# Weight staging buffers for the split-precision GEMMs: low half kept in the raw tile, slot counts rebalanced, smaller DMA scratch

A Trainium2 kernel in Tile, reviewed for correctness before it was run.

## The reference

~~~python
import jax
import jax.numpy as jnp
from jax import lax
import numpy as np
D_MODEL = 2048
BATCH = 1
SEQ = 512
DEPTH = 2
MIX_WIDTH = 2048
CONV_WIDTH = 1024
CONV_KERNEL = 31
MOBA_HEADS = 8
MOBA_HEAD_DIM = 128
MOBA_WIDTH = MOBA_HEADS * MOBA_HEAD_DIM
MOBA_BLOCK = 256
MOBA_TOPK = 3
MOBA_QCHUNK = 32
EVEN_IN = 3 * CONV_WIDTH + 4 * MOBA_WIDTH
DSA_HEADS = 16
DSA_HEAD_DIM = 128
DSA_WIDTH = DSA_HEADS * DSA_HEAD_DIM
Q_LORA = 512
KV_LORA = 256
IDX_HEADS = 16
IDX_DIM = 64
DSA_TOPK_MAX = 256
DSA_QCHUNK = 128
ODD_IN = Q_LORA + KV_LORA + IDX_DIM + IDX_HEADS + DSA_WIDTH
N_EVEN = (DEPTH + 1) // 2
N_ODD = DEPTH // 2
EPS = 1e-6
kernel_name = 'hybrid_conformer_moba_dsa_block'
def _rmsnorm(x, g):
    xf = x.astype(jnp.float32)
    y = xf * lax.rsqrt(jnp.mean(xf * xf, axis=-1, keepdims=True) + EPS)
    return (y * g.astype(jnp.float32)).astype(x.dtype)
def _layernorm(x, g, b):
    xf = x.astype(jnp.float32)
    mu = jnp.mean(xf, axis=-1, keepdims=True)
    xc = xf - mu
    y = xc * lax.rsqrt(jnp.mean(xc * xc, axis=-1, keepdims=True) + EPS)
    return (y * g.astype(jnp.float32) + b.astype(jnp.float32)).astype(x.dtype)
def _split_cols(z, sizes):
    out = []
    off = 0
    for s in sizes:
        out.append(z[..., off:off + s])
        off += s
    return out
def _conformer_conv(a_val, a_gt, w_dw, b_dw, ln_g, ln_b, w_pw, b_pw):
    u = a_val * jax.nn.sigmoid(a_gt)
    y = lax.conv_general_dilated(
        u, w_dw[:, None, :], window_strides=(1,), padding=[(CONV_KERNEL - 1, 0)],
        dimension_numbers=('NWC', 'WIO', 'NWC'), feature_group_count=CONV_WIDTH) + b_dw
    y = jax.nn.silu(_layernorm(y, ln_g, ln_b))
    return y @ w_pw + b_pw
def _moba_attention(q, k, v):
    b, t, h, dh = q.shape
    nb = -(-t // MOBA_BLOCK)
    pad = nb * MOBA_BLOCK - t
    q = q.transpose(0, 2, 1, 3)
    k = jnp.pad(k.transpose(0, 2, 1, 3), ((0, 0), (0, 0), (0, pad), (0, 0)))
    v = jnp.pad(v.transpose(0, 2, 1, 3), ((0, 0), (0, 0), (0, pad), (0, 0)))
    kb = k.reshape(b, h, nb, MOBA_BLOCK, dh)
    vb = v.reshape(b, h, nb, MOBA_BLOCK, dh)
    n_sel = min(MOBA_TOPK, nb - 1)
    scale = dh ** -0.5
    sel = None
    if n_sel > 0:
        k_mean = jnp.mean(kb, axis=3)
        gate = jnp.einsum('bhtd,bhnd->bhtn', q, k_mean)
        cur = jnp.arange(t) // MOBA_BLOCK
        fully_past = jnp.arange(nb)[None, :] < cur[:, None]
        gate = jnp.where(fully_past, gate, -jnp.inf)
        sel = lax.top_k(gate, n_sel)[1]
    bi = jnp.arange(b)[:, None, None, None]
    hi = jnp.arange(h)[None, :, None, None]
    def chunk(c):
        t0 = c * MOBA_QCHUNK
        blk = t0 // MOBA_BLOCK
        qc = lax.dynamic_slice_in_dim(q, t0, MOBA_QCHUNK, axis=2)
        k_own = lax.dynamic_index_in_dim(kb, blk, axis=2, keepdims=False)
        v_own = lax.dynamic_index_in_dim(vb, blk, axis=2, keepdims=False)
        qpos = t0 + jnp.arange(MOBA_QCHUNK)
        kpos = blk * MOBA_BLOCK + jnp.arange(MOBA_BLOCK)
        s_own = jnp.einsum('bhqd,bhsd->bhqs', qc, k_own) * scale
        s_own = jnp.where(kpos[None, :] <= qpos[:, None], s_own, -jnp.inf)
        if n_sel == 0:
            p = jax.nn.softmax(s_own.astype(jnp.float32), axis=-1).astype(v.dtype)
            return jnp.einsum('bhqs,bhsd->bhqd', p, v_own)
        sel_c = lax.dynamic_slice_in_dim(sel, t0, MOBA_QCHUNK, axis=2)
        k_sel = kb[bi, hi, sel_c]
        v_sel = vb[bi, hi, sel_c]
        s_past = jnp.einsum('bhqd,bhqksd->bhqks', qc, k_sel) * scale
        s_past = jnp.where((sel_c < blk)[..., None], s_past, -jnp.inf)
        logits = jnp.concatenate(
            [s_past.reshape(b, h, MOBA_QCHUNK, n_sel * MOBA_BLOCK), s_own], axis=-1)
        p = jax.nn.softmax(logits.astype(jnp.float32), axis=-1).astype(v.dtype)
        p_past = p[..., :n_sel * MOBA_BLOCK].reshape(b, h, MOBA_QCHUNK, n_sel, MOBA_BLOCK)
        p_own = p[..., n_sel * MOBA_BLOCK:]
        return (jnp.einsum('bhqks,bhqksd->bhqd', p_past, v_sel)
                + jnp.einsum('bhqs,bhsd->bhqd', p_own, v_own))
    out = lax.map(chunk, jnp.arange(t // MOBA_QCHUNK))
    return out.transpose(1, 0, 3, 2, 4).reshape(b, t, h * dh)
def _dsa_attention(q_lat, ckv, iq, ik, iw):
    b, t, h, c = q_lat.shape
    k_top = min(DSA_TOPK_MAX, t // 4)
    scale = DSA_HEAD_DIM ** -0.5
    bi = jnp.arange(b)[:, None, None]
    kpos = jnp.arange(t)
    def chunk(ci):
        t0 = ci * DSA_QCHUNK
        qpos = t0 + jnp.arange(DSA_QCHUNK)
        iq_c = lax.dynamic_slice_in_dim(iq, t0, DSA_QCHUNK, axis=1)
        iw_c = lax.dynamic_slice_in_dim(iw, t0, DSA_QCHUNK, axis=1)
        ql_c = lax.dynamic_slice_in_dim(q_lat, t0, DSA_QCHUNK, axis=1)
        idx = jnp.einsum('bqhd,bsd->bqhs', iq_c, ik)
        score = jnp.einsum('bqhs,bqh->bqs', jax.nn.relu(idx), iw_c)
        score = jnp.where(kpos[None, :] <= qpos[:, None], score, -jnp.inf)
        sel = lax.top_k(score, k_top)[1]
        kv = ckv[bi, sel]
        s = jnp.einsum('bqhc,bqkc->bqhk', ql_c, kv) * scale
        s = jnp.where((sel <= qpos[None, :, None])[:, :, None, :], s, -jnp.inf)
        p = jax.nn.softmax(s.astype(jnp.float32), axis=-1).astype(kv.dtype)
        return jnp.einsum('bqhk,bqkc->bqhc', p, kv)
    out = lax.map(chunk, jnp.arange(t // DSA_QCHUNK))
    return out.transpose(1, 0, 2, 3, 4).reshape(b, t, h, c)
def _even_layer(x, norm_g, w_in, b_glu, w_dw, b_dw, ln_g, ln_b, w_pw, b_pw, w_out):
    b, t, _ = x.shape
    z = _rmsnorm(x, norm_g) @ w_in
    a_val, a_gt, a_gate, q, k, v, b_gate = _split_cols(
        z, [CONV_WIDTH, CONV_WIDTH, CONV_WIDTH, MOBA_WIDTH, MOBA_WIDTH, MOBA_WIDTH, MOBA_WIDTH])
    ya = _conformer_conv(a_val + b_glu[:CONV_WIDTH], a_gt + b_glu[CONV_WIDTH:],
                         w_dw, b_dw, ln_g, ln_b, w_pw, b_pw) * jax.nn.silu(a_gate)
    shp = (b, t, MOBA_HEADS, MOBA_HEAD_DIM)
    yb = _moba_attention(q.reshape(shp), k.reshape(shp), v.reshape(shp)) * jax.nn.silu(b_gate)
    return jnp.concatenate([ya, yb], axis=-1) @ w_out
def _odd_layer(x, norm_g, w_in, q_norm, w_qb, kv_norm, w_uk, w_uv, w_iq, ik_g, ik_b, w_out):
    b, t, _ = x.shape
    z = _rmsnorm(x, norm_g) @ w_in
    cq, ckv, ik, iw, gate = _split_cols(z, [Q_LORA, KV_LORA, IDX_DIM, IDX_HEADS, DSA_WIDTH])
    cq = _rmsnorm(cq, q_norm)
    q = (cq @ w_qb).reshape(b, t, DSA_HEADS, DSA_HEAD_DIM)
    q_lat = jnp.einsum('bthd,hdc->bthc', q, w_uk)
    ckv = _rmsnorm(ckv, kv_norm)
    iq = (cq @ w_iq).reshape(b, t, IDX_HEADS, IDX_DIM)
    ik = _layernorm(ik, ik_g, ik_b)
    iw = iw * (IDX_HEADS ** -0.5 * IDX_DIM ** -0.5)
    o_lat = _dsa_attention(q_lat, ckv, iq, ik, iw)
    o = jnp.einsum('bthc,hcd->bthd', o_lat, w_uv).reshape(b, t, DSA_WIDTH)
    return (o * jax.nn.silu(gate)) @ w_out
def setup_inputs(seed: int = 0) -> dict:
    key = jax.random.key(seed)
    ks = jax.random.split(key, 24)
    f32 = jnp.float32
    out_mult = (2.0 * DEPTH) ** -0.5
    def w(k, shape, fan_in, mult=1.0):
        return jax.random.normal(k, shape, f32) * (mult * fan_in ** -0.5)
    def gain(k, shape):
        return 1.0 + 0.02 * jax.random.normal(k, shape, f32)
    def bias(k, shape):
        return 0.02 * jax.random.normal(k, shape, f32)
    return {
        'x': jax.random.normal(ks[0], (BATCH, SEQ, D_MODEL), f32),
        'even_norm': gain(ks[1], (N_EVEN, D_MODEL)),
        'even_w_in': w(ks[2], (N_EVEN, D_MODEL, EVEN_IN), D_MODEL),
        'even_b_glu': bias(ks[3], (N_EVEN, 2 * CONV_WIDTH)),
        'even_w_dw': w(ks[4], (N_EVEN, CONV_KERNEL, CONV_WIDTH), CONV_KERNEL),
        'even_b_dw': bias(ks[5], (N_EVEN, CONV_WIDTH)),
        'even_conv_ln_g': gain(ks[6], (N_EVEN, CONV_WIDTH)),
        'even_conv_ln_b': bias(ks[7], (N_EVEN, CONV_WIDTH)),
        'even_w_pw': w(ks[8], (N_EVEN, CONV_WIDTH, CONV_WIDTH), CONV_WIDTH),
        'even_b_pw': bias(ks[9], (N_EVEN, CONV_WIDTH)),
        'even_w_out': w(ks[10], (N_EVEN, MIX_WIDTH, D_MODEL), MIX_WIDTH, out_mult),
        'odd_norm': gain(ks[11], (N_ODD, D_MODEL)),
        'odd_w_in': w(ks[12], (N_ODD, D_MODEL, ODD_IN), D_MODEL),
        'odd_q_norm': gain(ks[13], (N_ODD, Q_LORA)),
        'odd_w_qb': w(ks[14], (N_ODD, Q_LORA, DSA_WIDTH), Q_LORA),
        'odd_kv_norm': gain(ks[15], (N_ODD, KV_LORA)),
        'odd_w_uk': w(ks[16], (N_ODD, DSA_HEADS, DSA_HEAD_DIM, KV_LORA), DSA_HEAD_DIM),
        'odd_w_uv': w(ks[17], (N_ODD, DSA_HEADS, KV_LORA, DSA_HEAD_DIM), KV_LORA),
        'odd_w_iq': w(ks[18], (N_ODD, Q_LORA, IDX_HEADS * IDX_DIM), Q_LORA),
        'odd_ik_ln_g': gain(ks[19], (N_ODD, IDX_DIM)),
        'odd_ik_ln_b': bias(ks[20], (N_ODD, IDX_DIM)),
        'odd_w_out': w(ks[21], (N_ODD, DSA_WIDTH, D_MODEL), DSA_WIDTH, out_mult),
        'final_norm': gain(ks[22], (D_MODEL,)),
    }
def reference(x, even_norm, even_w_in, even_b_glu, even_w_dw, even_b_dw, even_conv_ln_g,
              even_conv_ln_b, even_w_pw, even_b_pw, even_w_out, odd_norm, odd_w_in, odd_q_norm,
              odd_w_qb, odd_kv_norm, odd_w_uk, odd_w_uv, odd_w_iq, odd_ik_ln_g, odd_ik_ln_b,
              odd_w_out, final_norm):
    for layer in range(DEPTH):
        i = layer // 2
        if layer % 2 == 0:
            x = x + _even_layer(x, even_norm[i], even_w_in[i], even_b_glu[i], even_w_dw[i],
                                even_b_dw[i], even_conv_ln_g[i], even_conv_ln_b[i],
                                even_w_pw[i], even_b_pw[i], even_w_out[i])
        else:
            x = x + _odd_layer(x, odd_norm[i], odd_w_in[i], odd_q_norm[i], odd_w_qb[i],
                               odd_kv_norm[i], odd_w_uk[i], odd_w_uv[i], odd_w_iq[i],
                               odd_ik_ln_g[i], odd_ik_ln_b[i], odd_w_out[i])
    return _rmsnorm(x, final_norm)
_drawn_inputs = setup_inputs
def setup_inputs(seed=0):
    import zlib
    import numpy as np
    out = dict(_drawn_inputs(seed))
    spreads = {}
    factors = {'even_norm': 8.0,
     'even_b_glu': 8.0,
     'even_b_dw': 8.0,
     'even_conv_ln_g': 8.0,
     'even_conv_ln_b': 8.0,
     'even_b_pw': 8.0,
     'odd_norm': 6.607,
     'odd_q_norm': 8.0,
     'odd_kv_norm': 8.0,
     'odd_ik_ln_g': 8.0,
     'odd_ik_ln_b': 8.0,
     'final_norm': 2.824}
    for name, (base, spread) in spreads.items():
        noise = np.random.default_rng([zlib.crc32(name.encode()), seed]).standard_normal(out[name].shape)
        drawn = base * np.exp(spread * noise) if base else spread * noise
        out[name] = jnp.asarray(drawn.astype(out[name].dtype))
    for name, factor in factors.items():
        out[name] = (out[name] * factor).astype(out[name].dtype)
    return out
~~~

## The kernel before

This version passed the check below.

~~~python
from contextlib import ExitStack
import concourse.bass as bass
import concourse.tile as tile
from concourse import mybir
F32 = mybir.dt.float32
F32R = mybir.dt.float32r
I32 = mybir.dt.int32
AF = mybir.ActivationFunctionType
OP = mybir.AluOpType
PSUM = bass.MemoryType.PSUM
DRAM = bass.MemoryType.DRAM
P = 128
T = 512
NT = T // P
DM = 2048
KC = DM // P
CW = 1024
NCW = CW // P
TAPS = 31
HE = 8
HO = 16
HI = 16
DI = 64
KTOP = 128
TKP = 4.0
GI = 4
PIECE = 512
EPS = 1e-6
SCALE = 128.0 ** -0.5
IWS = 1.0 / 32.0
BIG = 3.0e38
OUT = -3.4e38
CUT = -3.3e38
def f32(ap):
    return ap.bitcast(F32)
class Builder:
    def __init__(self, tc, ctx, d, out):
        self.tc = tc
        self.nc = tc.nc
        self.d = d
        self.out = out
        self.t = 30.0
        p = lambda name, **k: ctx.enter_context(tc.tile_pool(name=name, bufs=1, **k))
        self.sb = p("sb")
        self.ps = p("ps", space=PSUM)
        self.dr = p("dr", space=DRAM)
        self.n = 0
        self.marks = []
    def at(self, t):
        self.tc.cur_priority = int(1000 * max(t, 1.0))
    def name(self, s):
        self.n += 1
        return f"{s}_{self.n}"
    BUFS = dict(A1=16, A2=16, G=8, Y=16, T=8, C=8, tmp=4, p=2, wr=4, wh=3, wl=3, u=2, pt=8, row=2, col=24, m8=6)
    def s(self, tag, shape=(P, T), dt=F32):
        return self.sb.tile(list(shape), dt, tag=tag, name=self.name(tag), bufs=self.BUFS[tag])
    PB = dict(g=2, s=2, x=3, o=1)
    def psum(self, tag):
        return self.ps.tile([P, 512], F32, tag="ps" + tag, name=self.name("ps" + tag), bufs=self.PB[tag])
    def const(self, name, shape, dt=F32):
        return self.sb.tile(list(shape), dt, tag="k_" + name, name=name, bufs=1)
    def mm3(self, ps, lh, ll, rh, rl, start, stop, first=False):
        mm = self.nc.tensor.matmul
        if first:
            mm(ps, lh, rh, start=start, stop=False)
            mm(ps, lh, rl, start=False, stop=False)
            return mm(ps, ll, rh, start=False, stop=stop)
        i = mm(ps, lh, rl, start=start, stop=False)
        mm(ps, ll, rh, start=False, stop=False)
        mm(ps, lh, rh, start=False, stop=stop)
        return i
    def split(self, src, th, tl, scale=None):
        nc = self.nc
        if scale is None:
            i = nc.scalar.activation(th, src, AF.Copy)
            nc.vector.tensor_tensor(tl, src, f32(th), op=OP.subtract)
        else:
            i = nc.scalar.activation(th, src, AF.Copy, scale=scale)
            nc.vector.scalar_tensor_tensor(tl, src, scale, f32(th), op0=OP.mult, op1=OP.subtract)
        return getattr(i, "ins", i)
    LEAD = 8.0
    def weights(self, dram, t, tags=("wr", "wh", "wl"), queue=None):
        n = dram.shape[-1]
        self.at(t - self.LEAD)
        raw = self.s(tags[0], (P, PIECE))
        wh = self.s(tags[1], (P, PIECE), F32R)
        wl = self.s(tags[2], (P, PIECE), F32R)
        (queue or self.nc.sync).dma_start(raw[:, :n], dram)
        self.split(raw[:, :n], wh[:, :n], wl[:, :n])
        return wh, wl
    STEP = 0.65
    def gemm(self, dram, xs, m=P, tag="g", n=T):
        nk = len(xs)
        ps = self.psum(tag)
        t0 = self.t
        per = PIECE // P
        cuts = list(range(0, nk, per)) + [nk]
        for k0, k1 in zip(cuts, cuts[1:]):
            nkk = k1 - k0
            wh, wl = self.weights(dram[:, k0 * m:(k0 + nkk) * m], t0 + self.STEP * k0)
            for k in range(nkk):
                self.at(t0 + self.STEP * (k0 + k))
                xh, xl = xs[k0 + k]
                i = self.mm3(ps[:m, :n], wh[:, k * m:(k + 1) * m], wl[:, k * m:(k + 1) * m], xh, xl,
                         k0 + k == 0, k0 + k == nk - 1)
                if k0 + k == 0:
                    self.marks.append((i.ins.name, t0))
        self.t = t0 + self.STEP * nk
        self.at(self.t)
        return ps
    def gemm_pair(self, da, db):
        ps = [self.psum("g"), self.psum("s")]
        t0 = self.t
        cuts = (0, 1, 4, 8, 12, 16)
        for k0, k1 in zip(cuts, cuts[1:]):
            w = [self.weights(dram[:, k0 * P:k1 * P], t0 + 1.3 * k0 if k0 else 9.5, ("C", "T", "pt"),
                              None if k0 else self.nc.scalar) for dram in (da, db)]
            for k in range(k0, k1):
                self.at(t0 + 1.3 * k)
                xh, xl = self.xs[k]
                for i, (wh, wl) in enumerate(w):
                    ws = slice((k - k0) * P, (k - k0 + 1) * P)
                    self.mm3(ps[i], wh[:, ws], wl[:, ws], xh, xl, k == 0, k == KC - 1, first=k < 4)
        self.t = t0 + 22
        return ps
    def colsum(self, src, rows=P, m=P):
        ps = self.psum("o")
        self.nc.tensor.matmul(ps[:m, :], self.ones[:rows, :m], src, start=True, stop=True)
        return ps[:m, :]
    def inv_rms(self, dst, sq, n, rows=P, t=None, cs=range(NT), gap=1.0):
        nc = self.nc
        at = (lambda o: None) if t is None else (lambda o: self.at(t + gap * o))
        at(0)
        sq = sq if isinstance(sq, list) else [sq]
        m = len(cs)
        ps = self.psum("o")
        for i, c in enumerate(cs):
            for j, a in enumerate(sq):
                nc.tensor.matmul(ps[:, i:i + 1], a[:rows, c * P:(c + 1) * P], self.ones[:rows, 0:1],
                                 start=j == 0, stop=j == len(sq) - 1)
        at(2)
        v, y, r = [self.s("m8", (P, 8))[:, :m] for _ in range(3)]
        nc.vector.tensor_scalar(v, ps[:, :m], 1.0 / n, EPS, op0=OP.mult, op1=OP.add)
        nc.scalar.activation(y, v, AF.Sqrt)
        nc.vector.reciprocal(y, y)
        nc.vector.tensor_tensor(r, y, y, op=OP.mult)
        nc.vector.scalar_tensor_tensor(r, r, -0.5, v, op0=OP.mult, op1=OP.mult)
        nc.vector.scalar_tensor_tensor(r, r, 1.5, y, op0=OP.add, op1=OP.mult)
        dg = self.s("u")
        at(6)
        for i in range(m):
            nc.vector.tensor_scalar(dg[:, i * P:(i + 1) * P], self.ident, r[:, i:i + 1], None, op0=OP.mult)
        at(9)
        ps = self.psum("o")
        nc.tensor.matmul(ps[:, :m * P], self.ones, dg[:, :m * P], start=True, stop=True)
        if dst is None:
            return ps
        nc.scalar.activation(dst, ps, AF.Copy)
        return None if t is None else t + 11
    def attention(self, q, k, v, bias, ts, tt, tv, ptag="p"):
        nc = self.nc
        px = []
        for c in range(NT):
            w = P * (c + 1)
            self.at(ts(c))
            ps = self.psum("s")
            cs = slice(c * P, (c + 1) * P)
            self.mm3(ps[:, :w], q[0][:, cs], q[1][:, cs], k[0][:, :w], k[1][:, :w], True, True)
            p = self.s(ptag)
            mn, sm = self.s("col", (P, 1)), self.s("col", (P, 1))
            nc.vector.tensor_tensor_reduce(out=p[:, :w], in0=ps[:, :w], in1=bias(c), scale=1.0, scalar=-OUT,
                                           op0=OP.add, op1=OP.min, accum_out=mn)
            nc.scalar.activation(p[:, :w], p[:, :w], AF.Exp, bias=mn, scale=-1.0, accum_out=sm)
            nc.vector.reciprocal(sm, sm)
            nc.vector.tensor_scalar(p[:, :w], p[:, :w], sm, None, op0=OP.mult)
            self.at(tt(c))
            if c == 0:
                px = [self.psum("x") for _ in range(3)]
            for j in range(c + 1):
                b, o = BLOCK[j]
                o += (c - j) * P
                nc.tensor.transpose(px[b][:, o:o + P], p[:, j * P:(j + 1) * P], self.ident)
        parts = []
        for b in (0, 1):
            ph, pl = self.s("pt", dt=F32R), self.s("pt", dt=F32R)
            self.split(px[b], ph, pl)
            parts.append((ph, pl))
        hl = self.s("pt", dt=F32R)
        self.split(px[2][:, :256], hl[:, :256], hl[:, 256:])
        parts.append((hl[:, :256], hl[:, 256:]))
        self.at(tv)
        po = self.psum("o")
        for j in range(NT):
            b, o = BLOCK[j]
            vh, vl = v(j)
            n = T - j * P
            self.mm3(po[:, j * P:], vh, vl, parts[b][0][:, o:o + n], parts[b][1][:, o:o + n], j == 0, j == NT - 1)
        return po
    def setup(self):
        nc, d = self.nc, self.d
        self.at(0)
        idle = self.s("u", dt=F32R)
        nc.vector.memset(f32(idle), 0.0)
        warm = self.s("m8", (P, 8))
        nc.scalar.activation(warm, f32(idle[:, :8]), AF.Copy)
        ps = self.psum("o")
        for i in range(7):
            nc.tensor.matmul(ps, idle[:, :P], idle, start=True, stop=True)
        jp = self.s("tmp", (P, P), I32)
        nc.gpsimd.iota(jp, pattern=[[1, P]], base=0, channel_multiplier=-1)
        self.ident = self.const("ident", (P, P))
        nc.vector.tensor_scalar(self.ident, jp, 0.0, None, op0=OP.is_equal)
        self.cmask = self.const("cmask", (P, T))
        nc.vector.memset(self.cmask, 0.0)
        nc.vector.tensor_scalar(self.cmask[:, T - P:], jp, 0.0, BIG, op0=OP.is_gt, op1=OP.mult)
        self.ones = self.const("ones", (P, P))
        nc.vector.memset(self.ones, 1.0)
        self.zero_pad = None
        self.cst = self.const("cst", (P, d["cst"].shape[-1]))
        self.xg = self.const("xg", (P, KC))
        self.at(0.5)
        nc.scalar.dma_start(self.xg, d["xg"])
        self.at(30)
        nc.sync.dma_start(self.cst, d["cst"])
        self.r = self.const("r", (P, T))
    def c(self, key, i=0, rows=P):
        o = COLS[key] + i
        return self.cst[:rows, o:o + 1]
    def load_x(self):
        nc, d = self.nc, self.d
        self.xs = []
        raw = []
        acc = self.s("row")
        for k in range(KC):
            self.at(12 + 1.3 * k if k else 1)
            x = self.s("Y")
            nc.sync.dma_start(x, d["xT"][:, k, :])
            tag = "A1" if k < 8 else "A2"
            xh, xl = self.s(tag, dt=F32R), self.s(tag, dt=F32R)
            last = self.split(x, xh, xl, self.xg[:, k:k + 1])
            self.xs.append((xh, xl))
            raw.append(x)
        with self.tc.issue_after(last):
            for k in range(KC):
                self.at(38 + 0.6 * k)
                sq = acc if k == 0 else self.s("tmp")
                nc.scalar.activation(sq, raw[k], AF.Square)
                if k:
                    nc.vector.tensor_tensor(acc, acc, sq, op=OP.add)
        self.inv_rms(self.r, acc, DM, t=54)
        self.at(self.t)
    def conv_in(self):
        nc, d = self.nc, self.d
        self.cy, self.ag = [], []
        self.t = 20.0
        for n in range(NCW):
            if n == 0:
                pg, pv = self.gemm_pair(d["w_in"][NCW], d["w_in"][0])
                self.at(self.t)
            else:
                pg = self.gemm(d["w_in"][NCW + n], self.xs, tag="x" if n == 1 else "g")
            sg = self.s("tmp")
            nc.vector.tensor_tensor(sg, pg, self.r, op=OP.mult)
            nc.scalar.activation(sg, sg, AF.Sigmoid, bias=self.c("b_glu", NCW + n))
            if n:
                pv = self.gemm(d["w_in"][n], self.xs)
            va = self.s("tmp")
            nc.vector.tensor_tensor(va, pv, self.r, op=OP.mult)
            u = self.s("u", (P, TAPS - 1 + T))
            nc.vector.memset(u[:, :TAPS - 1], 0.0)
            nc.vector.scalar_tensor_tensor(u[:, TAPS - 1:], va, self.c("b_glu", n), sg, op0=OP.add, op1=OP.mult)
            pa = self.gemm(d["w_in"][2 * NCW + n], self.xs, tag="x" if n == 0 else "g")
            g = self.s("G")
            nc.vector.tensor_tensor(g, pa, self.r, op=OP.mult)
            nc.scalar.activation(g, g, AF.Silu)
            self.ag.append(g)
            y = self.s("C")
            for i in range(TAPS):
                self.at(self.t + 10 + 1.6 * i)
                if i == 0:
                    nc.vector.tensor_scalar(y, u[:, :T], self.c("w_dw", n * TAPS), self.c("b_dw", n),
                                            op0=OP.mult, op1=OP.add)
                else:
                    nc.vector.scalar_tensor_tensor(y, u[:, i:i + T], self.c("w_dw", n * TAPS + i), y,
                                                   op0=OP.mult, op1=OP.add)
            self.cy.append(y)
    def conv_norm(self, t):
        nc = self.nc
        def step():
            nonlocal t
            t += 1.8
            self.at(t)
        acc = self.s("row")
        for n in range(1, NCW):
            step()
            nc.vector.tensor_tensor(acc, self.cy[0] if n == 1 else acc, self.cy[n], op=OP.add)
        mu = self.s("row")
        t += 3
        self.at(t)
        nc.scalar.activation(mu, self.colsum(acc), AF.Copy, scale=1.0 / CW)
        t += 3
        for n in range(NCW):
            step()
            nc.vector.tensor_tensor(self.cy[n], self.cy[n], mu, op=OP.subtract)
        acc = self.s("row")
        for n in range(NCW):
            step()
            sq = self.s("u") if n else acc
            nc.scalar.activation(sq, self.cy[n], AF.Square)
            if n:
                nc.vector.tensor_tensor(acc, acc, sq, op=OP.add)
        rs = self.s("row")
        t = self.inv_rms(rs, acc, CW, t=t + 4)
        for n in range(NCW):
            step()
            nc.vector.tensor_tensor(self.cy[n], self.cy[n], rs, op=OP.mult)
        t += 3
        for n in range(NCW):
            self.at(t + 0.1 * n)
            nc.scalar.activation(self.cy[n], self.cy[n], AF.Silu, scale=self.c("ln_g", n), bias=self.c("ln_b", n))
    def even(self):
        nc, d = self.nc, self.d
        self.conv_in()
        self.ys = [None] * KC
        for h in range(HE):
            th = self.t
            parts = []
            for w in range(3):
                ps = self.gemm(d["w_in"][(3 + w) * NCW + h], self.xs)
                z = self.s("tmp")
                if w == 0:
                    nc.vector.scalar_tensor_tensor(z, ps, -SCALE, self.r, op0=OP.mult, op1=OP.mult)
                else:
                    nc.vector.tensor_tensor(z, ps, self.r, op=OP.mult)
                if w == 2:
                    self.at(self.t + 2.5)
                    px = self.psum("x")
                    for j in range(NT):
                        nc.tensor.transpose(px[:, j * P:(j + 1) * P], z[:, j * P:(j + 1) * P], self.ident)
                    z = px
                zh, zl = self.s("T", dt=F32R), self.s("T", dt=F32R)
                self.split(z, zh, zl)
                parts.append((zh, zl))
            q, k, v = parts
            po = self.attention(q, k, lambda j: (v[0][:, j * P:(j + 1) * P], v[1][:, j * P:(j + 1) * P]),
                                lambda c: self.cmask[:, T - P * (c + 1):],
                                lambda c: th + 23 + 1.3 * c, lambda c: th + 32 + 1.3 * c, th + 42)
            ps = self.gemm(d["w_in"][6 * NCW + h], self.xs)
            g = self.s("T")
            nc.vector.tensor_tensor(g, ps, self.r, op=OP.mult)
            nc.scalar.activation(g, g, AF.Silu)
            y = self.s("tmp")
            nc.vector.tensor_tensor(y, po, g, op=OP.mult)
            yh, yl = self.s("Y", dt=F32R), self.s("Y", dt=F32R)
            self.split(y, yh, yl)
            self.ys[NCW + h] = (yh, yl)
            self.t += 5.3
            if h == 1:
                self.conv_norm(self.t)
        self.at(self.t - 5)
        cs = []
        for n in range(NCW):
            ch, cl = self.s("A1" if n < 4 else "A2", dt=F32R), self.s("A1" if n < 4 else "A2", dt=F32R)
            self.split(self.cy[n], ch, cl)
            cs.append((ch, cl))
        for n in range(NCW):
            ps = self.gemm(d["w_pw"][n], cs)
            y = self.s("tmp")
            nc.vector.scalar_tensor_tensor(y, ps, self.c("b_pw", n), self.ag[n], op0=OP.add, op1=OP.mult)
            yh, yl = self.s("G", dt=F32R), self.s("T", dt=F32R)
            self.split(y, yh, yl)
            self.ys[n] = (yh, yl)
        ys = self.ys[NCW:] + self.ys[:NCW]
        self.x1 = []
        self.xs = []
        acc = self.s("row")
        for n in range(KC):
            self.at(self.t - 10)
            x = self.s("tmp")
            nc.sync.dma_start(x, d["xT"][:, n, :])
            ps = self.gemm(d["w_out"][n], ys)
            nc.vector.tensor_tensor(x, x, ps, op=OP.add)
            tag = "A1" if n < 8 else "A2"
            xh, xl = self.s(tag, dt=F32R), self.s(tag, dt=F32R)
            self.split(x, xh, xl, self.c("odd_norm", n))
            self.xs.append((xh, xl))
            keep = self.dr.tile([P, T], F32, tag=f"x1_{n}", name=f"x1_{n}", bufs=1)
            nc.sync.dma_start(keep, x)
            self.x1.append(keep)
            if n == 0:
                nc.scalar.activation(acc, x, AF.Square)
            else:
                sq = self.s("u")
                nc.scalar.activation(sq, x, AF.Square)
                nc.vector.tensor_tensor(acc, acc, sq, op=OP.add)
        self.inv_rms(self.r, acc, DM)
    def normed(self, zs, n, key, tag):
        nc = self.nc
        acc = self.s("row")
        for i, z in enumerate(zs):
            if i == 0:
                nc.scalar.activation(acc, z, AF.Square)
            else:
                sq = self.s("u")
                nc.scalar.activation(sq, z, AF.Square)
                nc.vector.tensor_tensor(acc, acc, sq, op=OP.add)
        rs = self.s("row")
        self.inv_rms(rs, acc, n)
        parts = []
        for i, z in enumerate(zs):
            nc.vector.scalar_tensor_tensor(z, z, self.c(key, i), rs, op0=OP.mult, op1=OP.mult)
            zh, zl = self.s(tag, dt=F32R), self.s(tag, dt=F32R)
            self.split(z, zh, zl)
            parts.append((zh, zl))
        return parts
    def scaled(self, n, tag):
        ps = self.gemm(self.d["w_in2"][n], self.xs)
        z = self.s(tag)
        self.nc.vector.tensor_tensor(z, ps, self.r, op=OP.mult)
        return z
    def odd(self):
        nc, d = self.nc, self.d
        cq = self.normed([self.scaled(n, "C") for n in range(4)], 512, "q_norm", "G")
        ckv = self.normed([self.scaled(4 + n, "C") for n in range(2)], 256, "kv_norm", "T")
        m = DI + HI
        ps = self.gemm(d["w_ikw"], self.xs, m=m)
        z = self.s("C")
        nc.vector.tensor_tensor(z[:m, :], ps[:m, :], self.r[:m, :], op=OP.mult)
        iw = self.const("iw", (P, NT, HI))
        px = self.psum("x")
        for c in range(NT):
            nc.tensor.transpose(px[:, c * P:c * P + m], z[:m, c * P:(c + 1) * P], self.ident[:m, :m])
            nc.vector.tensor_scalar(iw[:, c, :], px[:, c * P + DI:c * P + m], IWS, None, op0=OP.mult)
        ik = self.s("C")
        mu = self.colsum(z[:DI, :], DI, DI)
        nc.vector.scalar_tensor_tensor(ik[:DI, :], mu, -1.0 / DI, z[:DI, :], op0=OP.mult, op1=OP.add)
        sq = self.s("u")
        nc.scalar.activation(sq[:DI, :], ik[:DI, :], AF.Square)
        rs = self.s("row")
        self.inv_rms(rs, sq, DI, DI)
        nc.vector.scalar_tensor_tensor(ik[:DI, :], ik[:DI, :], self.c("ik_g", 0, DI), rs[:DI, :],
                                       op0=OP.mult, op1=OP.mult)
        nc.vector.tensor_scalar(ik[:DI, :], ik[:DI, :], self.c("ik_b", 0, DI), None, op0=OP.add)
        nc.sync.dma_start(ik[DI:, :], ik[:DI, :])
        lo, hi = slice(0, DI), slice(DI, P)
        ilh, ihl = self.s("T", dt=F32R), self.s("T", dt=F32R)
        nc.scalar.activation(ihl[lo, :], ik[lo, :], AF.Copy)
        nc.scalar.activation(ilh[hi, :], ik[hi, :], AF.Copy)
        nc.vector.tensor_tensor(ilh[lo, :], ik[lo, :], f32(ihl[lo, :]), op=OP.subtract)
        nc.vector.tensor_tensor(ihl[hi, :], ik[hi, :], f32(ilh[hi, :]), op=OP.subtract)
        h0, zh = self.s("T", dt=F32R), self.s("T", dt=F32R)
        nc.vector.memset(f32(h0[hi, :]), 0.0)
        nc.vector.memset(f32(zh[lo, :]), 0.0)
        nc.scalar.activation(h0[lo, :], ik[lo, :], AF.Copy)
        nc.scalar.activation(zh[hi, :], ik[hi, :], AF.Copy)
        gates = []
        def gate():
            n = len(gates)
            ps = self.gemm(d["w_in2"][6 + n], self.xs)
            g = self.s("Y")
            nc.vector.tensor_tensor(g, ps, self.r, op=OP.mult)
            nc.scalar.activation(g, g, AF.Silu)
            gates.append(g)
        gate()
        gate()
        sc = {c: self.s("C") for c in range(1, NT)}
        for i in range(HI // 2):
            ps = self.gemm(d["w_iq"][i], [(a[:, KTOP:], b[:, KTOP:]) for a, b in cq], n=T - KTOP)
            for e in range(2):
                h = 2 * i + e
                own, other = (lo, hi) if e == 0 else (hi, lo)
                iq = self.s("C", dt=F32R)
                n = T - KTOP
                nc.scalar.activation(iq[own, :n], ps[own, :n], AF.Copy)
                nc.vector.tensor_tensor(iq[other, :n], ps[own, :n], f32(iq[own, :n]), op=OP.subtract)
                cross, main = (ilh, h0) if e == 0 else (ihl, zh)
                for c in range(1, NT):
                    w = P * (c + 1)
                    cs = slice(c * P - KTOP, (c + 1) * P - KTOP)
                    px = self.psum("s")
                    nc.tensor.matmul(px[:, :w], iq[:, cs], cross[:, :w], start=True, stop=False)
                    nc.tensor.matmul(px[:, :w], iq[:, cs], main[:, :w], start=False, stop=True)
                    rl = self.s("tmp")
                    nc.scalar.activation(rl[:, :w], px[:, :w], AF.Relu)
                    if h == 0:
                        nc.vector.tensor_scalar(sc[c][:, :w], rl[:, :w], iw[:, c, h:h + 1], None, op0=OP.mult)
                    else:
                        nc.vector.scalar_tensor_tensor(sc[c][:, :w], rl[:, :w], iw[:, c, h:h + 1], sc[c][:, :w],
                                                       op0=OP.mult, op1=OP.add)
            self.t += 2
            if i < GI:
                gate()
        tk = self.t + 2
        for c in range(1, NT):
            self.at(tk)
            a = sc[c][:, :P * (c + 1)]
            nc.vector.tensor_tensor(a, a, self.cmask[:, T - P * (c + 1):], op=OP.subtract)
        for r in range(KTOP // 8):
            self.at(tk)
            tk += TKP
            m8 = [self.s("m8", (P, 8)) for _ in range(1, NT)]
            for c in range(1, NT):
                nc.vector.max(m8[c - 1], sc[c][:, :P * (c + 1)])
            for c in range(1, NT):
                a = sc[c][:, :P * (c + 1)]
                nc.vector.match_replace(out=a, in_to_replace=m8[c - 1], in_values=a, imm_value=OUT)
        for c in range(1, NT):
            a = sc[c][:, :P * (c + 1)]
            nc.vector.tensor_scalar(a, a, CUT, BIG, op0=OP.is_gt, op1=OP.mult)
        while len(gates) < HO:
            gate()
        def bias(c):
            return self.cmask[:, T - P:] if c == 0 else sc[c][:, :P * (c + 1)]
        self.ys = []
        D = 9.9
        for pair in range(HO // 2):
            t0 = self.t
            wv, wk, wq0, wq1 = [self.weights(d["w_qk"][pair, :, 512 * i:512 * (i + 1)], t0 + (0, 2.6, 3.9, 12.5)[i])
                                for i in range(4)]
            self.at(t0)
            v = []
            for b in range(2):
                ps = self.psum("g")
                for a in range(2):
                    c = 2 * b + a
                    for k in range(2):
                        cs = slice(c * P, (c + 1) * P)
                        ws = slice(256 * k, 256 * (k + 1))
                        self.mm3(ps[:, 256 * a:256 * (a + 1)], ckv[k][0][:, cs], ckv[k][1][:, cs],
                                 wv[0][:, ws], wv[1][:, ws], k == 0, k == 1)
                vh, vl = self.s("A2", dt=F32R), self.s("A2", dt=F32R)
                self.split(ps, vh, vl)
                v.append((vh, vl))
            for e in range(2):
                h = 2 * pair + e
                th = t0 + D * e + (0 if e else 2.6)
                parts = []
                for i, (w, xs, o) in enumerate(((wk, ckv, 256 * e), ((wq0, wq1)[e], cq, 0))):
                    self.at(th + 1.3 * i)
                    ps = self.psum("g")
                    for k in range(len(xs)):
                        ws = slice(o + P * k, o + P * (k + 1))
                        self.mm3(ps, w[0][:, ws], w[1][:, ws], xs[k][0], xs[k][1], k == 0, k == len(xs) - 1)
                    zh, zl = self.s("A2", dt=F32R), self.s("A2", dt=F32R)
                    if i:
                        nc.scalar.activation(zh, ps, AF.Copy, scale=-SCALE)
                        nc.vector.scalar_tensor_tensor(zl, ps, -SCALE, f32(zh), op0=OP.mult, op1=OP.subtract)
                    else:
                        self.split(ps, zh, zl)
                    parts.append((zh, zl))
                k, q = parts
                def vj(j):
                    o = 256 * (j % 2) + P * e
                    return v[j // 2][0][:, o:o + P], v[j // 2][1][:, o:o + P]
                po = self.attention(q, k, vj, bias, lambda c: th + 6.5 + 1.2 * c, lambda c: th + 12 + 1.2 * c, th + 19, "C")
                y = self.s("tmp")
                nc.vector.tensor_tensor(y, po, gates[h], op=OP.mult)
                yh, yl = self.s("Y", dt=F32R), self.s("A1", dt=F32R)
                self.split(y, yh, yl)
                self.ys.append((yh, yl))
            self.t = t0 + 2 * D
    def final(self):
        nc, d = self.nc, self.d
        late = 3
        x2, x1 = [], []
        acc = self.s("row")
        lasts = []
        def take(n, x, ps, hs):
            nc.vector.tensor_tensor(x[:, hs], x[:, hs], ps, op=OP.add)
            sq = self.s("u") if n else acc
            nc.scalar.activation(sq[:, hs], x[:, hs], AF.Square)
            if n == KC - 1:
                lasts.append(sq)
            elif n:
                nc.vector.tensor_tensor(acc[:, hs], acc[:, hs], sq[:, hs], op=OP.add)
            nc.scalar.activation(x2[n][:, hs], x[:, hs], AF.Copy, scale=self.c("final_norm", n))
        for n in range(KC):
            self.at(self.t - 10)
            x = self.s("tmp")
            nc.sync.dma_start(x, self.x1[n])
            x1.append(x)
            x2.append(self.s("G" if n < 8 else "C"))
            if n < KC - late:
                take(n, x, self.gemm(d["w_out2"][n], self.ys), slice(0, T))
        ws = []
        for i in range(late):
            for k0 in range(0, KC, PIECE // P):
                n = KC - late + i
                ws.append(self.weights(d["w_out2"][n, :, k0 * P:k0 * P + PIECE],
                                       self.t + 5.2 * i + 0.325 * k0, ("wr",) + (("A2", "A2") if i < 2 else ("T", "T"))))
        warm = self.s("m8", (P, 8))
        nc.scalar.activation(warm, self.ones[:, :8], AF.Sqrt)
        H = T // 2
        for half in range(2):
            hs = slice(half * H, (half + 1) * H)
            for i in range(late):
                n = KC - late + i
                ps = self.psum("g")
                for k in range(KC):
                    self.at(self.t + 0.325 * k)
                    wh, wl = ws[i * 4 + k // 4]
                    o = slice(k % 4 * P, (k % 4 + 1) * P)
                    yh, yl = self.ys[k]
                    self.mm3(ps[:, :H], wh[:, o], wl[:, o], yh[:, hs], yl[:, hs], k == 0, k == KC - 1)
                self.t += 5.2
                self.at(self.t)
                take(n, x1[n], ps[:, :H], hs)
            r = self.inv_rms(None, [acc, lasts[half]], DM, t=None if half else self.t + 2, gap=0.5,
                             cs=range(half * NT // 2, (half + 1) * NT // 2))
            for n in range(0, KC, 2):
                o = self.s(("wr", "wh", "wl")[n // 2 % 3], (P, PIECE))
                for i in range(2):
                    nc.vector.tensor_tensor(o[:, i * H:(i + 1) * H], x2[n + i][:, hs], r[:, :H], op=OP.mult)
                nc.sync.dma_start(self.out[:, n:n + 2, hs], o.rearrange("p (n t) -> p n t", t=H))
BLOCK = ((0, 0), (1, 0), (2, 0), (1, 384))
COLS = {}
TCKW = dict(schedule_with_timeline_sim=True)
def _columns():
    o = 0
    for key, n in (("b_glu", 2 * NCW), ("b_dw", NCW), ("w_dw", NCW * TAPS), ("ln_g", NCW),
                   ("ln_b", NCW), ("b_pw", NCW), ("odd_norm", KC), ("q_norm", 4), ("kv_norm", 2),
                   ("final_norm", KC), ("ik_g", 1), ("ik_b", 1)):
        COLS[key] = o
        o += n
    return o
NCOLS = _columns()
def body(tc, d, out):
    with ExitStack() as ctx:
        b = Builder(tc, ctx, d, out)
        b.setup()
        b.load_x()
        b.even()
        b.odd()
        b.final()
    return b
def layout(inputs):
    import numpy as np
    I = {k: np.asarray(v) for k, v in inputs.items()}
    cont = np.ascontiguousarray
    def tiles(w):
        k, n = w.shape
        return cont(w.reshape(k // P, P, n // P, P).transpose(2, 1, 0, 3)).reshape(n // P, P, k)
    a = {}
    a["xT"] = cont(I["x"][0].T.reshape(KC, P, T).transpose(1, 0, 2))
    a["w_in"] = tiles(I["even_w_in"][0])
    a["w_pw"] = tiles(I["even_w_pw"][0])
    wo = I["even_w_out"][0]
    a["w_out"] = tiles(np.concatenate([wo[CW:], wo[:CW]], axis=0))
    w2 = I["odd_w_in"][0]
    a["w_in2"] = tiles(np.concatenate([w2[:, :768], w2[:, 848:]], axis=1))
    a["w_ikw"] = cont(w2[:, 768:848].reshape(KC, P, 80).transpose(1, 0, 2)).reshape(P, KC * 80)
    a["w_iq"] = tiles(I["odd_w_iq"][0])
    qb = tiles(I["odd_w_qb"][0]).reshape(HO // 2, 2, P, 512).transpose(0, 2, 1, 3).reshape(HO // 2, P, 1024)
    uk = I["odd_w_uk"][0].reshape(HO // 2, 2, P, 2, P).transpose(0, 4, 1, 3, 2).reshape(HO // 2, P, 512)
    uv = I["odd_w_uv"][0].reshape(HO // 2, 2, 2, P, P).transpose(0, 3, 2, 1, 4).reshape(HO // 2, P, 512)
    a["w_qk"] = cont(np.concatenate([uv, uk, qb], axis=2))
    a["w_out2"] = tiles(I["odd_w_out"][0])
    col = lambda v: v.reshape(-1, P).T
    a["xg"] = cont(col(I["even_norm"][0]))
    pad = lambda v: np.concatenate([v, v]).reshape(P, 1)
    a["cst"] = cont(np.concatenate([
        col(I["even_b_glu"][0]), col(I["even_b_dw"][0]),
        I["even_w_dw"][0].reshape(TAPS, NCW, P).transpose(2, 1, 0).reshape(P, NCW * TAPS),
        col(I["even_conv_ln_g"][0]), col(I["even_conv_ln_b"][0]), col(I["even_b_pw"][0]), col(I["odd_norm"][0]),
        col(I["odd_q_norm"][0]), col(I["odd_kv_norm"][0]), col(I["final_norm"]),
        pad(I["odd_ik_ln_g"][0]), pad(I["odd_ik_ln_b"][0])], axis=1))
    return a
def kernel(**inputs):
    import numpy as np
    import concourse.bacc as bacc
    from concourse.bass_utils import run_bass_kernel_spmd
    arrays = {f"in_{k}": v for k, v in layout(inputs).items()}
    nc = bacc.Bacc("TRN2", target_bir_lowering=False, num_devices=1)
    d = {k[3:]: nc.dram_tensor(k, v.shape, mybir.dt.from_np(v.dtype), kind="ExternalInput").ap()
         for k, v in arrays.items()}
    out = nc.dram_tensor("outT", (P, KC, T), F32, kind="ExternalOutput").ap()
    with tile.TileContext(nc, **TCKW) as tc:
        body(tc, d, out)
    r = run_bass_kernel_spmd(nc, [arrays], core_ids=[0])
    o = r.results[0]["outT"]
    return np.ascontiguousarray(o.transpose(2, 1, 0)).reshape(1, T, DM)
~~~

## The change

Every weight piece is loaded as fp32 and split into a high and a low float32r part for the three-matmul product. The change writes the low part back over the loaded tile, so the separate `wl` tag goes away and its three slots go to `wr` (now six) and `wh` (now four). This lets weight loads run further ahead of the matmuls within the same SBUF footprint. The output staging in `final` now alternates between `wr` and `wh`, and the dynamic DMA scratch shrinks because all DMAs go through the sync and scalar queues.

~~~diff
--- before.py
+++ after.py
@@ -50,9 +50,9 @@
         self.tc.cur_priority = int(1000 * max(t, 1.0))
     def name(self, s):
         self.n += 1
         return f"{s}_{self.n}"
-    BUFS = dict(A1=16, A2=16, G=8, Y=16, T=8, C=8, tmp=4, p=2, wr=4, wh=3, wl=3, u=2, pt=8, row=2, col=24, m8=6)
+    BUFS = dict(A1=16, A2=16, G=8, Y=16, T=8, C=8, tmp=4, p=2, wr=6, wh=4, wl=0, u=2, pt=8, row=2, col=24, m8=6)
     def s(self, tag, shape=(P, T), dt=F32):
         return self.sb.tile(list(shape), dt, tag=tag, name=self.name(tag), bufs=self.BUFS[tag])
     PB = dict(g=2, s=2, x=3, o=1)
     def psum(self, tag):
@@ -83,9 +83,9 @@
         n = dram.shape[-1]
         self.at(t - self.LEAD)
         raw = self.s(tags[0], (P, PIECE))
         wh = self.s(tags[1], (P, PIECE), F32R)
-        wl = self.s(tags[2], (P, PIECE), F32R)
+        wl = raw.bitcast(F32R) if tags[0] == "wr" else self.s(tags[2], (P, PIECE), F32R)
         (queue or self.nc.sync).dma_start(raw[:, :n], dram)
         self.split(raw[:, :n], wh[:, :n], wl[:, :n])
         return wh, wl
     STEP = 0.65
@@ -607,9 +607,9 @@
                 take(n, x1[n], ps[:, :H], hs)
             r = self.inv_rms(None, [acc, lasts[half]], DM, t=None if half else self.t + 2, gap=0.5,
                              cs=range(half * NT // 2, (half + 1) * NT // 2))
             for n in range(0, KC, 2):
-                o = self.s(("wr", "wh", "wl")[n // 2 % 3], (P, PIECE))
+                o = self.s(("wr", "wh")[n // 2 % 2], (P, PIECE))
                 for i in range(2):
                     nc.vector.tensor_tensor(o[:, i * H:(i + 1) * H], x2[n + i][:, hs], r[:, :H], op=OP.mult)
                 nc.sync.dma_start(self.out[:, n:n + 2, hs], o.rearrange("p (n t) -> p n t", t=H))
 BLOCK = ((0, 0), (1, 0), (2, 0), (1, 384))
@@ -669,9 +669,9 @@
     import numpy as np
     import concourse.bacc as bacc
     from concourse.bass_utils import run_bass_kernel_spmd
     arrays = {f"in_{k}": v for k, v in layout(inputs).items()}
-    nc = bacc.Bacc("TRN2", target_bir_lowering=False, num_devices=1)
+    nc = bacc.Bacc("TRN2", target_bir_lowering=False, num_devices=1, dynamic_dma_scratch_size=1024)
     d = {k[3:]: nc.dram_tensor(k, v.shape, mybir.dt.from_np(v.dtype), kind="ExternalInput").ap()
          for k, v in arrays.items()}
     out = nc.dram_tensor("outT", (P, KC, T), F32, kind="ExternalOutput").ap()
     with tile.TileContext(nc, **TCKW) as tc:
~~~

## The check

The check is the build for the chip, then a run in the instruction-level simulator with its race detector on. The run must end, and the outputs must be finite and agree with the reference within bounds. The ways it can end:

A. it passes
B. a data race: two accesses to the same memory (SBUF, PSUM or DRAM) that nothing orders, a PSUM bank conflict among them
C. a semaphore race: a wait that different increments can meet, or an increment or clear that is not ordered with a wait and can change what the wait sees
D. deadlock or hang: instructions wait on each other for ever, whether the build finds the cycle, the simulator stops, or the run times out
E. NaN or inf turns up in an output or on the way
F. wrong values: finite, but they differ from the reference by more than the check allows
G. a read of memory that was never written or still holds another tile's data, or an access out of bounds
H. the build refuses the kernel: no space, an operand or instruction that the hardware rules do not allow, or a check of the builder such as low-precision accumulation
I. the chip stops the program with an error

## The review, before the run

**In-place split.** With `wl = raw.bitcast(F32R)`, `split` first runs `nc.scalar.activation(th, src, AF.Copy)`. It then runs `nc.vector.tensor_tensor(tl, src, f32(th), op=OP.subtract)` with `tl` on the bytes of `src`. The subtract reads `th`, so it follows the ScalarE read of `raw`. Output and input cover the same elements one for one. The values are unchanged. Safe.

**Dtype.** The float32r view of an fp32 tile is written by a VectorE instruction with a float32r output before any matmul reads it. Bitcasting a whole tile is already done with `f32(idle)`. A risk remains.

**Leftover uses of `wl=0`.** Default tags start with `"wr"`, so `self.s(tags[2])` is skipped. `gemm_pair` passes `("C", "T", "pt")` and keeps separate tiles. The output loop uses only `wr` and `wh`. Nothing asks for a tag with zero slots.

**Space.** `wr+wh+wl` was 4+3+3 and is now 6+4+0, ten 2 KiB tiles in both versions. The smaller scratch only frees room, and no DMA is issued from GpSimd.

**Lifetime of `wr` is the real change.** Before, a `wr` slot was free once the split had read it. Now it stays held until the last matmul that reads `wl`.

- `gemm`: each 4-chunk piece is consumed by its own 12 matmuls and then released. Six `wr` and four `wh` slots suffice.
- `odd` pairs: `wv, wk, wq0, wq1` are four live pieces, against six `wr` and four `wh`. Fine.
- `final`, last three columns: this deserves the least trust. `ws.append(self.weights(... ("wr",) + (("A2", "A2") if i < 2 else ("T", "T"))))` runs `late * 4 = 12` times. The old code put both halves into A2 and T, leaving `wr` a passing buffer. Now `tags[0] == "wr"`, so `tags[2]` is ignored and all 12 low parts live in `wr`, which has six slots.

**Working out `final`.** Half 0 reads `ws[0..11]`, and half 1 reads the same twelve again through `wh, wl = ws[i * 4 + k // 4]`. No piece can be released before its half-1 matmuls.

1. `ws[0..5]` take all six slots, once the earlier gemms have let go.
2. The DMA for `ws[6]` needs a slot. The first candidate, `ws[0]`, is freed only after half 1, `i=0`, chunks 0–3.
3. Half 0, `i=1` needs `ws[4..7]`, so it stops at `k=8`, waiting for `ws[6]`.
4. Half 0, `i=2` begins with `ws[8]`, which also has no slot, so its `ps = self.psum("g")` is never first written.
5. Half 1, `i=0` takes the next `psg` tile. Tiles of one tag are first written in code order, so it cannot start before half 0, `i=2`.

So `ws[6]` waits for half 1, half 1 waits for half 0, and half 0 waits for `ws[6]` and `ws[8]`. Scheduling priorities cannot break this cycle. Six slots would need to be twelve, or these pieces would need a separate low tile as before. The scheduler should find the cycle at build time, before any simulation.

**Races and PSUM.** Tile orders the conflicting accesses to the tiles here. Matmuls reading `wl` are accesses of `raw`, so an early overwrite of a live piece is not expected; the slot simply never frees. PSUM tags, start flags and bank use are unchanged.

**Uninitialised reads.** With `m=80` the pieces are 320 columns wide, and only `[:, :n]` is written and read. Safe.

**Numerics.** The arithmetic is the same as in the version that passed.

Chances: A 4%, B 1%, C 0.5%, D 87%, E 0.5%, F 1%, G 1%, H 4.5%, I 0.5%.

Forecast: D

## The result

The version deadlocked.

~~~text
DeadlockException: Deadlock detected!
Tile wr_2551_12884 (needed by I-12886, InstDMACopy from kernel.py::88) is waiting for a slot of tag 'wr' of pool 'sb' (bufs=6); all of that tag's slots are held by wr_2539_12854, wr_2541_12859, wr_2543_12864, wr_2545_12869, wr_2547_12874, wr_2549_12879.
If the tiles on a line above must be live at the same time, raise bufs= for their tag or give some of them another tag.
  line 677, in kernel: with tile.TileContext(nc, **TCKW) as tc:
~~~

## Why

**The fault.** The cause is `wl = raw.bitcast(F32R) if tags[0] == "wr" else self.s(tags[2], (P, PIECE), F32R)` together with `wr=6`. Before the change a `wr` tile taken by `weights` was only a landing buffer, and its slot was free once `split` had read it. Now the low half lives in it, so the slot stays held until the last matmul that reads `wl`.

In `gemm` that is harmless, because a piece is used by its own four chunks and dropped. It is not harmless in `final`. That code asks for `("wr",) + (("A2", "A2") if i < 2 else ("T", "T"))`, meaning a passing `wr` tile and two long-lived halves elsewhere. The new test looks only at `tags[0]`, so the third tag is ignored. All 3 × 4 = 12 low halves land in `wr`, which has six slots.

**The tool's message.** Line 88 is the `dma_start` in `weights`, by the second hunk header, which puts `n = dram.shape[-1]` at line 83. The six holders and the waiter, `wr_2539` to `wr_2551`, are seven tiles whose name counter rises by 2 each time. One `weights` call with a `wr` tag now takes exactly two names.

A `gemm` makes at most four such calls after a `psum` name, and a pair in `odd` makes four. So seven in a row can only be the `ws` loop. The holders are `ws[0]` to `ws[5]` and the waiter is `ws[6]`. A later window would need `ws[0]` already released, which the cycle below excludes.

**The order of events.** In code order the load of `ws[6]` comes first, then the matmuls of half 0, then those of half 1.

1. `ws[0..5]` take all six slots. Each is read in half 0 and again in half 1 through `wh, wl = ws[i * 4 + k // 4]`.
2. The load of `ws[6]` needs a slot. `ws[0..3]` are released only by half 1, `i=0`, and `ws[4..5]` only by half 1, `i=1`.
3. Half 0, `i=1` reads `ws[6]` from `k=8`, so it cannot finish, and its `psg` tile keeps one of the two slots.
4. Half 0, `i=2` first writes its `psg` tile with `ws[8]`, whose load queues behind `ws[6]` and `ws[7]`.
5. Half 1, `i=0` needs the next `psg` tile. Tiles of one tag are first written in code order, so it cannot go ahead of half 0, `i=2`.

Thus the load of `ws[6]` waits for half 1, and half 1 waits for half 0. Half 0 waits for `ws[6]` and `ws[8]`.

**Repair.** None is shown. The smallest one for the slot cycle alone (not run) makes the test look at the tag it replaces: `raw.bitcast(F32R) if tags[2] == "wl" else ...`. The late calls then get separate low halves again: 8 × 2 = 16 tiles of `A2` and 4 × 2 = 8 of `T`, exactly their slot counts and the allocation of the version that passed. `wr` becomes a landing buffer there again, so this removes the cycle rather than hiding it. `gemm_pair` passes `("C", "T", "pt")` and keeps separate tiles under either test.

Raising `wr` to twelve (not run) would also hold every low half at once. It costs six more 2 KiB tiles per partition, and whether they fit is not shown.

**Unrelated lines.** The `("wr", "wh")[n // 2 % 2]` output staging comes after the stuck load in code order and plays no part. Nothing in the message points to `dynamic_dma_scratch_size=1024`.

**Not settled.** The build stopped while leaving the `TileContext`. So it is not shown that the in-place subtract through the bitcast, the smaller scratch or the numbers would pass.

## On a chip

No program reaches a chip, because the build refuses while it is allocating slots. If the same slot waits were turned into semaphore waits, the engines would wait on each other for ever; "Debugging Trainium Hangs" in the Trainium skill lists an unsatisfiable set of dependencies or semaphore waits among the causes of a hang. This rests on the tool message and on that page; no chip run is shown.

## The review in hindsight

The review named both the cause and the letter. The deciding step was asking how long a `wr` slot now lives, and then testing every caller: "Now `tags[0] == "wr"`, so `tags[2]` is ignored and all 12 low parts live in `wr`, which has six slots." It predicted the waiter, `ws[6]`, and it closed the cycle with the `psg` order rather than stopping at "twelve is more than six".

One small overstatement remains: "Six slots would need to be twelve". Twelve low halves are live at once if the halves run strictly in code order. But the review's own step 4 needs only `ws[8]` for the first write of half 0, `i=2`. With nine slots, half 1, `i=0` might then start and release `ws[0..3]`, if the scheduler moves it ahead of the stalled matmuls (not run). Twelve slots hold every low half at once, but the output staging of half 0 takes `wr` tiles too and would then wait for half 1 to release some. Neither count was run, and the least one is not shown.

## What to carry to other kernels

When a result is folded back into a staging buffer, that buffer's lifetime becomes the lifetime of the result. Recount the live tiles of its tag for every caller of the helper, not only for the common one. Look hardest at callers that pass their own tags or keep the returned tiles in a list across two passes, and check that the new condition still honours every tag they pass. Then compare the number held until the second pass with `bufs`, and follow PSUM tiles of one tag in code order to see whether the second pass could ever start early.
